# A change to a kernel

A Trainium2 kernel in raw Bass for eight cores. Each change is traced through the code before it is run; then its result is given, and at the end why.

## The inputs

From the reference program:

~~~python
D_MODEL = 1024
BATCH = 8
SEQ = 4096
DEPTH = 2
N_MEM = 256
HEAD_DIM = 64
MIX_HEADS = 12
MIX_WIDTH = MIX_HEADS * HEAD_DIM
MEM_HEADS = 4
MEM_WIDTH = MEM_HEADS * HEAD_DIM
CAT_WIDTH = MIX_WIDTH + MEM_WIDTH
D_FF = 2816
CONV_WIDTH = 4
LRU_C = 8.0
BLOCK_Q = 128
NORM_EPS = 1e-6
F32 = jnp.float32
kernel_name = "hybrid_rglru_fox_macaron_memxattn"
def setup_inputs(seed: int = 0) -> dict:
    key = jax.random.key(seed)
    ks = iter(jax.random.split(key, 40))
    n_lru = (DEPTH + 1) // 2
    n_fox = DEPTH // 2
    def nrm(shape, fan_in):
        return jax.random.normal(next(ks), shape, F32) * (fan_in ** -0.5)
    def gain(shape):
        return 1.0 + 0.1 * jax.random.normal(next(ks), shape, F32)
    def small(shape, s=0.1):
        return s * jax.random.normal(next(ks), shape, F32)
    x = jax.random.normal(next(ks), (BATCH, SEQ, D_MODEL), F32)
    mem = jax.random.normal(next(ks), (BATCH, N_MEM, D_MODEL), F32)
    u = jax.random.uniform(next(ks), (n_lru, MIX_WIDTH), F32, minval=0.9, maxval=0.999)
    a0 = u ** (1.0 / LRU_C)
    lru_lambda = jnp.log(a0) - jnp.log1p(-a0)
    return {
        "x": x,
        "mem": mem,
        "mem_norm_g": gain((D_MODEL,)),
        "mem_w_kv": nrm((D_MODEL, 2 * MEM_WIDTH), D_MODEL),
        "mem_k_norm_g": gain((HEAD_DIM,)),
        "ffn1_norm_g": gain((DEPTH, D_MODEL)),
        "ffn1_w_in": nrm((DEPTH, D_MODEL, 2 * D_FF), D_MODEL),
        "ffn1_w_out": nrm((DEPTH, D_FF, D_MODEL), D_FF),
        "mix_norm_g": gain((DEPTH, D_MODEL)),
        "mix_w_out": nrm((DEPTH, CAT_WIDTH, D_MODEL), CAT_WIDTH),
        "memq_norm_g": gain((DEPTH, HEAD_DIM)),
        "ffn2_norm_g": gain((DEPTH, D_MODEL)),
        "ffn2_w_in": nrm((DEPTH, D_MODEL, 2 * D_FF), D_MODEL),
        "ffn2_w_out": nrm((DEPTH, D_FF, D_MODEL), D_FF),
        "lru_w_in": nrm((n_lru, D_MODEL, 2 * MIX_WIDTH + MEM_WIDTH), D_MODEL),
        "lru_conv_w": nrm((n_lru, CONV_WIDTH, MIX_WIDTH), CONV_WIDTH),
        "lru_conv_b": small((n_lru, MIX_WIDTH), 0.01),
        "lru_w_rg": nrm((n_lru, MIX_HEADS, HEAD_DIM, HEAD_DIM), HEAD_DIM),
        "lru_b_rg": small((n_lru, MIX_WIDTH)),
        "lru_w_ig": nrm((n_lru, MIX_HEADS, HEAD_DIM, HEAD_DIM), HEAD_DIM),
        "lru_b_ig": small((n_lru, MIX_WIDTH)),
        "lru_lambda": lru_lambda,
        "fox_w_in": nrm((n_fox, D_MODEL, 3 * MIX_WIDTH + MIX_HEADS + MEM_WIDTH), D_MODEL),
        "fox_b_f": jax.random.uniform(next(ks), (n_fox, MIX_HEADS), F32, minval=1.0, maxval=6.0),
        "fox_q_norm_g": gain((n_fox, HEAD_DIM)),
        "fox_k_norm_g": gain((n_fox, HEAD_DIM)),
    }
~~~

## The kernel

This version passes the check below. Parts that the changes do not touch are left out, as marked.

~~~python
import contextlib
import itertools
import numpy as np
import concourse.bass as bass
import concourse.mybir as mybir
from concourse.bass_utils import run_bass_kernel_spmd
F32 = mybir.dt.float32
BF16 = mybir.dt.bfloat16
AF = mybir.ActivationFunctionType
ALU = mybir.AluOpType
D = 1024
S = 4096
DFF = 2816
NMEM = 256
HD = 64
MIXW = 768
KC = D // 128
FC = DFF // 128
EPS = 1e-6
S_TILES = S // 512
TT = 512
HALF = 0.5
class Buf:
    __slots__ = ("ap", "lw", "rd", "name", "al", "n")
    def __init__(self, ap, name=""):
        self.ap = ap if isinstance(ap, bass.AP) else ap[:]
        self.lw = None
        self.rd = {}
        self.name = name
        self.al = ()
class Q:
    def __init__(self, name, sem, is_pe=False):
        self.name = name
        self.sem = sem
        self.is_pe = is_pe
        self.count = 0
        self.prog = []
        self.waited = {}
        self.dma_sems = []
        self.dma_vals = []
        self.dma_toks = []
        self.dma_next = 0
        self.t = 0.0
LAT = 0.12
class FW:
    def __init__(self, nc, stack, n_dma_sems):
# ... lines 47 to 50 left out
        for name, is_pe in (("pe", True), ("act", False), ("dve", False), ("pool", False), ("sp", False)):
            sem = stack.enter_context(nc.semaphore(f"prog_{name}"))
            self.q[name] = Q(name, sem, is_pe)
        for name, n in n_dma_sems.items():
            q = self.q[name]
            for i in range(n):
                q.dma_sems.append(stack.enter_context(nc.semaphore(f"dma_{name}_{i}")))
                q.dma_vals.append(0)
                q.dma_toks.append(None)
    def _tokens(self, reads, writes):
        for b in reads:
            if b.lw is not None:
# ... lines 63 to 66 left out
        for b in writes:
# ... lines 68 to 70 left out
            for o in b.al:
                if o.lw is not None:
                    yield o.lw
                yield from o.rd.values()
    def ready(self, reads, writes):
        t = 0.0
        for tok in self._tokens(reads, writes):
            if tok[3] > t:
                t = tok[3]
        return t + LAT
    def _deps(self, q, reads, writes, extra=()):
        deps = {}
        t = 0.0
# ... lines 84 to 89 left out
        for k, (sem, val, owner, _) in deps.items():
# ... lines 91 to 96 left out
        return t
    def op(self, qname, fn, reads=(), writes=(), signal=True, cost=0.3):
        q = self.q[qname]
        t = self._deps(q, reads, writes)
        q.t = max(q.t, t) + cost
        if signal:
            q.count += 1
            tok = (q.sem, q.count, q, q.t)
        else:
            tok = (q.sem, q.count + 1, q, q.t)
        q.prog.append(("op", fn, signal))
        for b in writes:
            b.lw = tok
            b.rd = {}
        for b in reads:
            b.rd[q.name] = tok
    def dma(self, qname, out_ap, in_ap, reads=(), writes=(), nbytes=0):
        q = self.q[qname]
        i = q.dma_next
        q.dma_next = (i + 1) % len(q.dma_sems)
        sem = q.dma_sems[i]
        cur = q.dma_vals[i]
        extra = [q.dma_toks[i]] if cur > 0 else []
        t = self._deps(q, reads, writes, extra)
        q.t = max(q.t, t) + 0.06
        self.dma_free = max(self.dma_free, q.t) + nbytes / 250e3
        q.dma_vals[i] = cur + 16
        tok = (sem, cur + 16, None, self.dma_free + 2.0)
        q.dma_toks[i] = tok
        q.prog.append(("dma", out_ap, in_ap, sem))
        for b in writes:
            b.lw = tok
            b.rd = {}
        for b in reads:
            b.rd[("dma", id(sem))] = tok
    def finish(self):
        for name in ("sp", "act", "pool"):
            q = self.q[name]
            for sem, val in zip(q.dma_sems, q.dma_vals):
                if val > 0 and q.waited.get(id(sem), 0) < val:
                    q.prog.append(("wait", sem, val))
    def replay(self, qname, eng):
        q = self.q[qname]
        for item in q.prog:
            if item[0] == "wait":
                eng.wait_ge(item[1], item[2])
            elif item[0] == "op":
                inst = item[1](eng)
                if item[2]:
                    inst.then_inc(q.sem, 1)
            else:
                eng.dma_start(out=item[1], in_=item[2]).then_inc(item[3], 16)
class Ring:
    def __init__(self, bufs):
        self.bufs = bufs
        self.i = 0
        self.held = None
        self.pend = []
    def next(self):
        while True:
            b = self.bufs[self.i]
            self.i = (self.i + 1) % len(self.bufs)
            if b is not self.held:
                return b
WT_ELEMS = 2048
def weight_specs():
    sp = []
    for L in range(2):
        for nm, src_in, src_out in (("f1", "ffn1_w_in", "ffn1_w_out"), ("f2", "ffn2_w_in", "ffn2_w_out")):
            for g in range(DFF // 256):
                sp.append(((nm + "i", L, "g", g), src_in, L, g * 256, 256, 0, 8))
                sp.append(((nm + "i", L, "u", g), src_in, L, DFF + g * 256, 256, 0, 8))
            for oc in range(8):
                sp.append(((nm + "o", L, oc, 0), src_out, L, oc * 128, 128, 0, 11))
                sp.append(((nm + "o", L, oc, 1), src_out, L, oc * 128, 128, 11, 11))
        for g in range(4):
            sp.append((("mo", L, g), "mix_w_out", L, g * 256, 256, 0, 8))
    for g in range(7):
        sp.append((("mi", 0, g), "lru_w_in", 0, g * 256, 256, 0, 8))
    for g in range(6):
        sp.append((("mi", 1, g), "fox_w_in", 0, g * 256, 256, 0, 8))
    for g in range(3):
        sp.append((("mv", g), "fox_w_in", 0, 1536 + g * 256, 256, 0, 8))
    sp.append((("mf",), "fox_w_in", 0, 2304, 12, 0, 8))
    sp.append((("mq",), "fox_w_in", 0, 2316, 256, 0, 8))
    for g in range(2):
        sp.append((("kv", g), "mem_w_kv", None, g * 256, 256, 0, 8))
    sp.append((("gates",), None, None, 0, 128, 0, 12))
    return sp
def pack_weights(inp):
    sp = weight_specs()
    out = np.zeros((len(sp), 128, WT_ELEMS), np.float32)
    for i, (key, src, L, c0, ncols, k0, nk) in enumerate(sp):
        if key[0] == "gates":
            for c in range(6):
                for j, nm in ((0, "lru_w_rg"), (1, "lru_w_ig")):
                    blk = inp[nm][0]
                    o = (2 * c + j) * 128
                    out[i, 0:64, o:o + 64] = blk[2 * c]
                    out[i, 64:128, o + 64:o + 128] = blk[2 * c + 1]
            continue
        W = inp[src]
        if L is not None:
            W = W[L]
        Wr = W.reshape(W.shape[0] // 128, 128, W.shape[1])
        t = Wr[k0:k0 + nk, :, c0:c0 + ncols]
        out[i, :, :nk * ncols] = np.transpose(t, (1, 0, 2)).reshape(128, nk * ncols)
    return out
def vec_cols():
    cols = {}
    n = 0
    for L in range(2):
        for nm in ("ffn1_norm_g", "mix_norm_g", "ffn2_norm_g"):
            cols[(nm, L)] = n
            n += 8
    for nm, w in (("mem_norm_g", 8), ("mem_k_norm_g", 1), (("memq_norm_g", 0), 1), (("memq_norm_g", 1), 1),
                  ("conv_w", 24), ("conv_b", 6), ("b_rg", 6), ("b_ig", 6), ("lam", 6), ("b_f", 1),
                  ("fox_q_g", 1), ("fox_k_g", 1)):
        cols[nm] = n
        n += w
    cols["_n"] = n
    return cols
def pack_vecs(inp):
    cols = vec_cols()
    v = np.zeros((128, cols["_n"]), np.float32)
    def fm(a):
        return a.reshape(-1, 128).T
    for L in range(2):
        for nm in ("ffn1_norm_g", "mix_norm_g", "ffn2_norm_g"):
            v[:, cols[(nm, L)]:cols[(nm, L)] + 8] = fm(inp[nm][L])
    v[:, cols["mem_norm_g"]:cols["mem_norm_g"] + 8] = fm(inp["mem_norm_g"])
    rep = lambda a: np.concatenate([a, a])
    v[:, cols["mem_k_norm_g"]] = rep(inp["mem_k_norm_g"])
    for L in range(2):
        v[:, cols[("memq_norm_g", L)]] = rep(inp["memq_norm_g"][L])
    for tap in range(4):
        v[:, cols["conv_w"] + tap * 6: cols["conv_w"] + tap * 6 + 6] = fm(inp["lru_conv_w"][0, tap])
    v[:, cols["conv_b"]:cols["conv_b"] + 6] = fm(inp["lru_conv_b"][0])
    v[:, cols["b_rg"]:cols["b_rg"] + 6] = fm(inp["lru_b_rg"][0])
    v[:, cols["b_ig"]:cols["b_ig"] + 6] = fm(inp["lru_b_ig"][0])
    v[:, cols["lam"]:cols["lam"] + 6] = fm(inp["lru_lambda"][0])
    v[0:12, cols["b_f"]] = inp["fox_b_f"][0]
    v[:, cols["fox_q_g"]] = rep(inp["fox_q_norm_g"][0])
    v[:, cols["fox_k_g"]] = rep(inp["fox_k_norm_g"][0])
    return v
NEG = -240000.0
CB = {"ones": 0, "blk": 128, "ident": 256, "tri": 384, "sel": 512, "_n": 524}
def make_consts():
    cb = np.zeros((128, CB["_n"]), np.float32)
    cb[:, 0:128] = 1.0
    cb[0:64, 128:192] = 1.0
    cb[64:128, 192:256] = 1.0
    cb[:, 256:384] = np.eye(128, dtype=np.float32)
    cb[:, 384:512] = np.where(np.arange(128)[:, None] <= np.arange(128)[None, :], 0.0, NEG)
    for j in range(3):
        for h in range(12):
            cb[32 * j + h, 512 + h] = 1.0
    return {"constb": cb, "ident": np.eye(128, dtype=np.float32)}
def need(rd=(), wr=(), eng="pe"):
    return (eng, rd, wr)
class Prog:
    def __init__(self):
        self.stack = contextlib.ExitStack()
        nc = self.nc = bass.Bass("TRN2", target_bir_lowering=False, dynamic_dma_scratch_size=4096)
        self.fw = FW(nc, self.stack, {"sp": 16, "act": 8, "pool": 8})
        self.vc = vec_cols()
        self.widx = {k[0]: i for i, k in enumerate(weight_specs())}
        self.wspec = {k[0]: k for k in weight_specs()}
        nW = len(self.widx)
        dt = nc.dram_tensor
        self.x_d = dt("x", [8, 128, S], F32, kind="ExternalInput").ap()
        self.mem_d = dt("mem", [8, 128, NMEM], F32, kind="ExternalInput").ap()
        self.wts_d = dt("wts", [nW, 128, WT_ELEMS], F32, kind="ExternalInput").ap()
        self.vecs_d = dt("vecs", [128, self.vc["_n"]], F32, kind="ExternalInput").ap()
        self.constb_d = dt("constb", [128, CB["_n"]], F32, kind="ExternalInput").ap()
        self.ident_d = dt("ident", [128, 128], F32, kind="ExternalInput").ap()
        self.out_d = dt("out", [8, 128, S], F32, kind="ExternalOutput").ap()
        self.kc_d = dt("kcache", [6, 128, S], BF16, kind="Internal").ap()
        self.vc_d = dt("vcache", [6, 128, S // 128, 192], BF16, kind="Internal").ap()
        self.wbf_d = dt("wbf16", [nW, 128, WT_ELEMS], BF16, kind="Internal").ap()
        self.wconv = {}
        self.kc_bufs = {}
        self.vc_bufs = {}
        self._alloc()
        self._consts()
        self._run()
        self.fw.finish()
        self._emit()
    def sb(self, name, shape, dtype):
        return self.stack.enter_context(self.nc.sbuf_tensor("sb_" + name, shape, dtype))
    def bufs(self, name, n, shape, dtype):
        return [Buf(self.sb(f"{name}{i}", shape, dtype), f"{name}{i}") for i in range(n)]
    def _arena(self, plans):
        size = max(sum(-(-w // 32) * 32 for *_, w in p) for p in plans)
        self.sb("slab", [128, size // 4], F32)
        base = self.nc.sbuf_base - size
        placed = []
        for p in plans:
            off = base
            for name, shape, dtype, w in p:
                t = self.nc.alloc_sbuf_tensor_at("sb_" + name, shape, dtype, offset=off)
                placed.append((name, Buf(t, name), off, off + w))
                off += -(-w // 32) * 32
        for name, b, lo, hi in placed:
            b.al = tuple(o for _, o, l2, h2 in placed if o is not b and l2 < hi and lo < h2)
        return {name: b for name, b, _, _ in placed}
    def _alloc(self):
        nc = self.nc
        sb = self.sb
        B = Buf
        self.ident = B(sb("ident", [128, 128], F32))
        self.constb = B(sb("constb", [128, CB["_n"]], BF16))
        self.ones12 = B(sb("ones12", [128, 128], F32))
        self.vecs = B(sb("vecs", [128, self.vc["_n"]], F32))
        self.cL = B(sb("cL", [128, 24], F32))
        self.misc = B(sb("misc", [128, 8], F32))
        self.h = []
        for i in range(3):
            t = sb(f"hT{i}_", [128, 8, TT], F32)
            self.h.append([B(t[:, k, :], f"h{i}_{k}") for k in range(8)])
            self.h[-1][0].n = t
        self.ht = [hh[0].n for hh in self.h]
        self.rstd = self.bufs("rstd", 3, [128, TT], F32)
        self.xnF = []
        for i in range(2):
            xn = sb(f"xnF{i}_", [128, 8, TT], BF16)
            self.xnF.append([B(xn[:, k, :], f"xnF{i}_{k}") for k in range(8)])
        act = sb("act", [128, FC, TT], BF16)
        self.act = [B(act[:, k, :], f"act{k}") for k in range(FC)]
        cat = sb("cat", [128, 8, TT], BF16)
        self.cat = [B(cat[:, k, :], f"cat{k}") for k in range(8)]
        self.wF = Ring(self.bufs("wF", 5, [128, WT_ELEMS], BF16))
        self.wM = Ring(self.bufs("wM", 3, [128, WT_ELEMS], BF16))
        self.fth = Ring(self.bufs("fth", 3, [128, TT], F32))
        self.fsq = Ring(self.bufs("fsq", 2, [128, TT], BF16))
        self.msq = Ring(self.bufs("msq", 3, [128, TT], BF16))
        self.mrs = Ring(self.bufs("mrs", 2, [128, TT], F32))
        self.mkT = B(sb("mkT", [128, 2, NMEM], BF16), "mkT")
        self.mv = B(sb("mv", [128, 4, 192], BF16), "mv")
        self.hstate = self.bufs("hstate", 6, [128, 1], F32)
        self.tail = self.bufs("tail", 6, [128, 4], F32)
        self.cumT = B(sb("cumT", [128, 2], F32), "cumT")
        self.bias = B(sb("bias", [128, S // 128, 12], F32), "bias")
        qmn = sb("qmn", [128, 2, TT], BF16)
        self.qmn = [B(qmn[:, c, :], f"qmn{c}") for c in range(2)]
        self.pr = Ring(self.bufs("p", 6, [128, TT], BF16))
        xn = [(f"xnM{k}", [128, TT], BF16, 1024) for k in range(8)]
        lru = xn + [(f"xbr{c}", [128, TT + 4], F32, 4 * (TT + 4)) for c in range(6)]
        lru += [(f"lt{i}", [128, TT], F32, 2048) for i in range(12)]
        lru += [(f"xcb{i}", [128, TT], BF16, 1024) for i in range(6)]
        lru += [(f"gu{i}", [128, TT], F32, 2048) for i in range(3)]
        fox = [(f"osc{i}", [128, TT], F32, 2048) for i in range(2)]
        fox += [(f"cq{i}", [128, TT], F32, 2048) for i in range(2)]
        fox += [(f"kst{i}", [128, 1024], BF16, 2048) for i in range(3)]
        fox += [(f"vst{i}", [128, 8, 192], BF16, 3072) for i in range(3)]
        fox += [("vtok", [128, 6, 4, 192], BF16, 9216)]
        fox += [(f"qT{c}", [128, TT], BF16, 1024) for c in range(6)]
        fox += [(f"kT{c}", [128, TT], BF16, 1024) for c in range(6)]
        fox += [(f"eq{i}", [128, TT], F32, 2048) for i in range(2)]
        fox += [(f"tm{i}", [128, TT], F32, 2048) for i in range(3)]
        fox += [("cum", [128, TT], F32, 2048), ("chl", [128, TT], BF16, 1024)]
        a = self._arena([lru, fox])
        self.a = a
        self.xnM = [a[f"xnM{k}"] for k in range(8)]
        ring = lambda nm, n: Ring([a[f"{nm}{i}"] for i in range(n)])
        self.lt = [a[f"lt{i}"] for i in range(12)]
        self.xcb = [a[f"xcb{c}"] for c in range(6)]
        self.gu = ring("gu", 3)
        self.kst = ring("kst", 3)
        self.vst = ring("vst", 3)
        self.tm = ring("tm", 3)
        ps = [Buf(self.stack.enter_context(nc.psum_tensor(f"ps{i}", [128, 512], F32)), f"ps{i}") for i in range(8)]
        self.pF = Ring(ps[0:3])
        self.pS = Ring(ps[3:6])
        self.pO = Ring(ps[6:8])
    def vcol(self, key, off=0, p1=128):
        c = self.vc[key] + off
        return self.vecs.ap[0:p1, c:c + 1]
    def cb(self, nm, w=128):
        return self.constb.ap[:, CB[nm]:CB[nm] + w]
    def wtile(self, key, ring):
        fw = self.fw
        _, src, L, c0, ncols, k0, nk = self.wspec[key]
        n = nk * ncols
        idx = self.widx[key]
        wb = ring.next()
        if key in self.wconv:
            self.write_back(ring, 0)
            db = self.wconv[key]
            fw.dma("sp", wb.ap[:, 0:n], db.ap, (db,), (wb,), 256 * n)
        else:
            fw.dma("pool", wb.ap[:, 0:n], self.wts_d[idx, :, 0:n], (), (wb,), 512 * n)
            if key[0] != "kv":
                db = Buf(self.wbf_d[idx, :, 0:n], "wd")
                self.wconv[key] = db
                ring.pend.append((db, wb, n))
            self.write_back(ring, 2)
        return wb, wb.ap[:, 0:n].rearrange("p (k n) -> p k n", k=nk)
    def write_back(self, ring, keep):
        while len(ring.pend) > keep:
            db, wb, n = ring.pend.pop(0)
            self.fw.dma("sp", db.ap, wb.ap[:, 0:n], (wb,), (db,), 256 * n)
    def mm(self, ps, out_ap, lhsT, rhs, start, stop, rd, signal=None, cost=None):
        if cost is None:
            n = 1
            for d in out_ap.shape[1:]:
                n *= d
            cost = n / 2400.0 + 0.003
        self.fw.op("pe", lambda e: e.matmul(out_ap, lhsT, rhs, start=start, stop=stop), rd, [ps],
                   stop if signal is None else signal, cost)
    SETS = {"Tanh": ("A",), "Exp": ("A", "B"), "Ln": ("B",), "Sqrt": ("C",)}
    def actf(self, name, func, out_b, in_b, out_ap=None, in_ap=None, more=(), **kw):
        o = out_b.ap if out_ap is None else out_ap
        i = in_b.ap if in_ap is None else in_ap
        fw = self.fw
        sets = self.SETS.get(name, ())
        cost = 0.1 + i.shape[-1] / 1200.0 + 0.093 * sum(isinstance(v, bass.AP) for v in kw.values())
        if sets and fw.act_set not in sets:
            fw.act_set = sets[0]
            cost += 1.3
        fw.op("act", lambda e: e.activation(o, i, func, **kw), (in_b, *more), [out_b], cost=cost)
    def act_(self, func, *a, **kw):
        self.actf({AF.Exp: "Exp", AF.Tanh: "Tanh", AF.Ln: "Ln", AF.Sqrt: "Sqrt"}.get(func, ""), func, *a, **kw)
    def tt(self, eng, out_b, a_b, b_b, op, out_ap=None, a_ap=None, b_ap=None):
        o = out_b.ap if out_ap is None else out_ap
        a = a_b.ap if a_ap is None else a_ap
        b = b_b.ap if b_ap is None else b_ap
        n = o.shape[-1]
        self.fw.op(eng, lambda e: e.tensor_tensor(o, a, b, op), (a_b, b_b), [out_b],
                   cost=(n + 100) / 960.0 if eng == "dve" else 0.3 + n / 460.0)
    def ts(self, eng, out_b, in_b, s1, s2, op0, op1, out_ap=None, in_ap=None, more=()):
        o = out_b.ap if out_ap is None else out_ap
        i = in_b.ap if in_ap is None else in_ap
        if op1 is None:
            fn = lambda e: e.tensor_scalar(o, i, s1, None, op0)
        else:
            fn = lambda e: e.tensor_scalar(o, i, s1, s2, op0, op1)
        self.fw.op(eng, fn, (in_b, *more), [out_b], cost=(o.shape[-1] + 100) / 960.0)
    def stt(self, out_b, in0_b, scalar, in1_b, op0, op1, out_ap=None, in0_ap=None, in1_ap=None, more=()):
        o = out_b.ap if out_ap is None else out_ap
        a = in0_b.ap if in0_ap is None else in0_ap
        b = in1_b.ap if in1_ap is None else in1_ap
        self.fw.op("dve", lambda e: e.scalar_tensor_tensor(o, a, scalar, b, op0, op1), (in0_b, in1_b, *more),
                   [out_b], cost=(o.shape[-1] + (100 if isinstance(scalar, float) else 180)) / 960.0)
    def copy(self, eng, out_b, in_b, out_ap=None, in_ap=None):
        o = out_b.ap if out_ap is None else out_ap
        i = in_b.ap if in_ap is None else in_ap
        if eng == "act":
            fn = lambda e: e.copy(o, i)
        else:
            fn = lambda e: e.tensor_copy(o, i)
        n = o.shape[-1]
        cost = {"act": 0.1 + n / 1200.0, "dve": (n + 100) / 960.0, "pool": 0.3 + n / 900.0}[eng]
        self.fw.op(eng, fn, [in_b], [out_b], cost=cost)
    def rstd_from(self, ps, out_b, width, n=TT):
        self.act_(AF.Ln, out_b, ps, out_ap=out_b.ap[:, 0:n], in_ap=ps.ap[:, 0:n], bias=self.misc.ap[:, 0:1],
                  scale=1.0 / width, more=(self.misc,))
        self.act_(AF.Exp, out_b, out_b, out_ap=out_b.ap[:, 0:n], in_ap=out_b.ap[:, 0:n], scale=-0.5)
    def ssq(self, src, sqring, ps, k, n=TT):
        sq = sqring.next()
        self.act_(AF.Square, sq, src, out_ap=sq.ap[:, 0:n], in_ap=src.ap[:, 0:n])
        def add():
            yield need((sq,), (ps,) if k == 0 else ())
            self.mm(ps, ps.ap[:, 0:n], self.cb("ones"), sq.ap[:, 0:n], k == 0, k == 7, (sq, self.constb), True)
        return add()
    def norm_apply(self, src, gkey, rstd, dst, n=TT):
        for k in range(8):
            yield need((src[k], rstd), (dst[k],), "dve")
            self.stt(dst[k], src[k], self.vcol(gkey, k), rstd, ALU.mult, ALU.mult, out_ap=dst[k].ap[:, 0:n],
                     in0_ap=src[k].ap[:, 0:n], in1_ap=rstd.ap[:, 0:n], more=(self.vecs,))
    def headnorms(self, items, n=TT):
        sqs = []
        for ps, *_ in items:
            sq = self.msq.next()
            self.act_(AF.Square, sq, ps, out_ap=sq.ap[:, 0:n], in_ap=ps.ap[:, 0:n])
            sqs.append(sq)
        pns = []
        for sq in sqs:
            pn = self.pO.next()
            yield need((sq,), (pn,))
            self.mm(pn, pn.ap[:, 0:n], self.cb("blk"), sq.ap[:, 0:n], True, True, (sq, self.constb))
            pns.append(pn)
        rs = []
        for pn in pns:
            r = self.mrs.next()
            self.act_(AF.Ln, r, pn, out_ap=r.ap[:, 0:n], in_ap=pn.ap[:, 0:n], bias=self.misc.ap[:, 0:1],
                      scale=1.0 / HD, more=(self.misc,))
            rs.append(r)
        for r in rs:
            self.act_(AF.Exp, r, r, out_ap=r.ap[:, 0:n], in_ap=r.ap[:, 0:n], scale=-0.5)
        for (ps, gkey, out_b, out_ap), r in zip(items, rs):
            self.stt(out_b, ps, self.vcol(gkey), r, ALU.mult, ALU.mult, out_ap=out_ap, in0_ap=ps.ap[:, 0:n],
                     in1_ap=r.ap[:, 0:n], more=(self.vecs,))
    def load_x(self, t):
        i = t % 3
        self.fw.dma("sp", self.ht[i][:], self.x_d[:, :, t * TT:(t + 1) * TT].rearrange("k p s -> p k s"),
                    (), self.h[i], 4 * 128 * 8 * TT)
    def pre(self, task, dst):
        _, t, L, nm, mode = task
        h = self.h[t % 3]
        rstd = self.rstd[t % 3]
        if mode == "first":
            ps = self.pS.held = self.pS.next()
            for k in range(8):
                self.act_(AF.Square, dst[k], h[k])
                if k % 2:
                    yield need((dst[k],), (ps,) if k == 1 else ())
                    for kk in (k - 1, k):
                        self.mm(ps, ps.ap, self.cb("ones"), dst[kk].ap, kk == 0, kk == 7, (dst[kk], self.constb), True)
            self.pS.held = None
            self.rstd_from(ps, rstd, D)
        yield from self.norm_apply(h, ("ffn1_norm_g" if nm == "f1" else "ffn2_norm_g", L), rstd, dst)
    def ffn(self, task, xn, nxt, then=None):
        name, t, L, nm, mode = task
        h = self.h[t % 3]
        for g in range(DFF // 256):
            wg_b, wg = self.wtile((nm + "i", L, "g", g), self.wF)
            wu_b, wu = self.wtile((nm + "i", L, "u", g), self.wF)
            for fc in range(2):
                f = g * 2 + fc
                sl = slice(fc * 128, (fc + 1) * 128)
                pg = self.pF.next()
                pu = self.pF.next()
                for wb, w, p in ((wg_b, wg, pg), (wu_b, wu, pu)):
                    yield need((wb, xn[0]), (p,))
                    for k in range(8):
                        if k and k % 4 == 0:
                            yield need()
                        self.mm(p, p.ap, w[:, k, sl], xn[k].ap, k == 0, k == 7, (wb, xn[k]))
                    if p is pg:
                        th = self.fth.next()
                        self.act_(AF.Tanh, th, pg, scale=0.5)
                        self.stt(th, th, 1.0, pg, ALU.add, ALU.mult)
                    else:
                        self.tt("dve", self.act[f], th, pu, ALU.mult)
                    if self.left is not None:
                        left, self.left = self.left, None
# ... lines 534 to 541 left out
        prep = None
        for oc in range(8):
            py = py_ring.next()
            for half in range(2):
                wb, w = self.wtile((nm + "o", L, oc, half), self.wF)
                yield need((wb, self.act[half * 11 + 10]), (py,))
                for k in range(11):
                    if k and k % 4 == 0:
                        yield need()
                    kk = half * 11 + k
                    self.mm(py, py.ap, w[:, k, :], self.act[kk].ap, kk == 0, kk == FC - 1, (wb, self.act[kk]))
                if half == 1 and late is not None:
                    yield from late
# ... lines 555 to 571 left out
        def end():
            if late is not None:
                yield from late
                self.rstd_from(pss, self.rstd[t % 3], D)
            self.done.add(name)
# ... lines 577 to 579 left out
        _, _, L, nm, mode = tasks[0]
# ... lines 581 to 647 left out
        def end():
            if mode != "last":
                while late:
                    yield from late.pop(0)
                for i in range(2):
                    self.rstd_from(pss[i], self.rstd[tasks[i][1] % 3], D)
                self.pS.held = None
            for task in tasks:
                self.done.add(task[0])
# ... lines 657 to 671 left out
        before = {"C1": "B", "C2": "C1", "E": "D"}
# ... lines 673 to 677 left out
        def pre(job, side):
            for i, t in enumerate(job[1:]):
                yield from self.pre(((job[0], t), t) + kinds[job[0]], self.xnF[side + i])
# ... lines 681 to 700 left out
            def nxt():
                if j + 1 == len(jobs):
                    return ()
                job2 = jobs[j + 1]
                if job2[0] in before and any((before[job2[0]], t) not in self.done for t in job2[1:]):
                    return None
                if job2 == ("A", 3) or job2[0] == "A" and self.pS.held is not None:
                    return None
                return pre(job2, side2)
# ... lines 710 to 727 left out
        for kind, t in order:
# ... lines 729 to 731 left out
    def proj(self, wb, w, sl, n0=0):
        ps = self.pS.next()
        yield need((wb, *self.xnM), (ps,))
        for k in range(8):
            self.mm(ps, ps.ap, w[:, k, sl], self.xnM[k].ap, k == 0, k == 7, (wb, self.xnM[k]))
        return ps
    def memory(self):
        fw = self.fw
# ... lines 740 to 742 left out
        ps = self.pO.next()
# ... lines 744 to 751 left out
        items = []
# ... lines 753 to 770 left out
    def finalize(self, c, s0, s1):
        rec = self.mrs.next()
        self.act_(AF.Ln, rec, s0, out_ap=rec.ap[0:64, :], in_ap=s0.ap[64:128, :])
        self.act_(AF.Ln, rec, s1, out_ap=rec.ap[64:128, :], in_ap=s1.ap[0:64, :])
        self.act_(AF.Exp, rec, rec, scale=-1.0)
        for s, p in ((s0, slice(0, 64)), (s1, slice(64, 128))):
            self.tt("dve", self.cat[c], s, rec, ALU.mult, out_ap=self.cat[c].ap[p, :], a_ap=s.ap[p, :],
                    b_ap=rec.ap[p, :])
    LAP = 2
    def pairs(self, steps, banks):
        pend = []
        n = len(steps)
        for j in range(n + self.LAP):
            if j < n:
                pend.append((yield from steps[j][0]()))
            if j >= self.LAP:
                i = j - self.LAP
                yield need(pend[i], banks if i == 0 else ())
                steps[i][1](pend[i], i == 0, i == n - 1)
# ... lines 790 to 808 left out
                def values(p, first, last, nch=nch, c=c, banks=banks):
                    for h2 in range(2):
                        self.mm(banks[h2], banks[h2].ap, self.mv.ap[:, 2 * nch + c, 64 * h2:64 * h2 + 128],
                                p[h2].ap, first, last, (self.mv, p[h2]), True)
# ... lines 813 to 815 left out
    def out_proj(self, t, L):
# ... lines 817 to 833 left out
        self.rstd_from(pss, self.rstd[t % 3], D)
    def lru(self, t):
        fw = self.fw
        a = self.a
# ... lines 838 to 843 left out
        def conv(c):
            acc[c] = self.lt[c]
            self.ts("dve", acc[c], xbr[c], self.vcol("conv_w", c), self.vcol("conv_b", c), ALU.mult, ALU.add,
                    in_ap=xbr[c].ap[:, 0:TT], more=(self.vecs,))
            for tap in range(1, 4):
                yield need((), (), "dve")
                self.stt(acc[c], xbr[c], self.vcol("conv_w", tap * 6 + c), acc[c], ALU.mult, ALU.add,
                         in0_ap=xbr[c].ap[:, tap:tap + TT], more=(self.vecs,))
            xcb[c] = self.xcb[c]
            self.copy("act", xcb[c], acc[c])
# ... lines 854 to 862 left out
        wb, w = self.wtile(("mi", 0, 6), self.wM)
        items = []
# ... lines 865 to 870 left out
        def gelu(g):
            wb, w = self.wtile(("mi", 0, g), self.wM)
            for fc in range(2):
                c = 2 * g + fc - 6
                ps = yield from self.proj(wb, w, sl[fc])
                u = self.gu.next()
                self.act_(AF.Square, u, ps)
                self.ts("dve", u, u, 0.044715, 1.0, ALU.mult, ALU.add)
                self.tt("dve", u, u, ps, ALU.mult)
                self.act_(AF.Tanh, u, u, scale=0.7978845608028654)
                self.stt(self.cat[c], u, 1.0, ps, ALU.add, ALU.mult)
        tr, ti, m = {}, {}, {}
        tr_ap = [xbr[c].ap[:, 0:TT] for c in range(6)]
        for half in range(2):
# ... lines 885 to 901 left out
            for c in cs:
                self.act_(AF.Sqrt, m[c], m[c], scale=-0.0625, bias=self.misc.ap[:, 1:2], more=(self.misc,))
            for c in cs:
                yield need((ti[c], m[c]), (), "dve")
                self.tt("dve", ti[c], ti[c], m[c], ALU.mult)
                hst = self.hstate[c]
                fw.op("dve", lambda e, o=acc[c], x0=tr_ap[c], x1=ti[c], hst=hst: e.tensor_tensor_scan(
                    o.ap, x0, x1.ap, hst.ap, ALU.mult, ALU.add), (tr[c], ti[c], hst), [acc[c]], cost=1.25)
                self.copy("pool", hst, acc[c], in_ap=acc[c].ap[:, TT - 1:TT])
                yield need((acc[c],), (), "dve")
                self.tt("dve", self.cat[c], acc[c], self.cat[c], ALU.mult)
        yield from self.out_proj(t, 0)
    def forget(self, t):
        fw = self.fw
        a = self.a
        cum, cr, cmid, chl = a["cum"], self.tm.next(), self.msq.next(), a["chl"]
        p = slice(0, 12)
        if t > 0:
            dg = self.mrs.next()
            self.ts("dve", dg, self.ident, self.cumT.ap[p, 0:1], None, ALU.mult, None, out_ap=dg.ap[p, 0:12],
                    in_ap=self.ident.ap[p, 0:12], more=(self.cumT,))
            pb = self.pO.next()
            yield need((dg,), (pb,))
            self.mm(pb, pb.ap[:, 0:12], self.ones12.ap[p, 0:128], dg.ap[p, 0:12], True, True, (dg, self.ones12))
            o = self.bias.ap[:, 0:4 * t, :]
            b = pb.ap[:, 0:12].unsqueeze(1).broadcast_to([128, 4 * t, 12])
            fw.op("dve", lambda e: e.tensor_tensor(o, o, b, ALU.add), (self.bias, pb), [self.bias],
                  cost=0.15 + t * 0.05)
        wb, w = self.wtile(("mf",), self.wM)
        ps = self.pS.next()
        yield need((wb, *self.xnM), (ps,))
        for k in range(8):
            self.mm(ps, ps.ap[p, :], w[:, k, 0:12], self.xnM[k].ap, k == 0, k == 7, (wb, self.xnM[k]))
        lf = self.mrs.next()
        self.act_(AF.Exp, lf, ps, out_ap=lf.ap[p, :], in_ap=ps.ap[p, :], scale=-1.0, bias=self.misc.ap[p, 2:3],
                  more=(self.misc,))
        self.act_(AF.Ln, lf, lf, out_ap=lf.ap[p, :], in_ap=lf.ap[p, :], bias=self.ones12.ap[p, 0:1],
                  more=(self.ones12,))
        fw.op("dve", lambda e: e.tensor_tensor_scan(cum.ap[p, :], self.ones12.ap[p, 0:1].broadcast_to([12, TT]), lf.ap[p, :], 0.0, ALU.mult,
                                                     ALU.subtract), (lf, self.ones12), [cum], cost=1.1)
        self.copy("pool", self.cumT, cum, out_ap=self.cumT.ap[p, 0:1], in_ap=cum.ap[p, TT - 1:TT])
        fw.op("dve", lambda e: e.memset(chl.ap[0:96, :], 0.0), writes=[chl], cost=0.6)
        self.copy("dve", chl, cum, out_ap=chl.ap[0:12, :], in_ap=cum.ap[p, :])
        self.tt("dve", cr, cum, chl, ALU.subtract, out_ap=cr.ap[p, :], a_ap=cum.ap[p, :], b_ap=chl.ap[0:12, :])
        self.copy("dve", cmid, cr, out_ap=cmid.ap[p, :], in_ap=cr.ap[p, :])
        self.copy("act", chl, cmid, out_ap=chl.ap[32:44, :], in_ap=cmid.ap[p, :])
        self.tt("dve", chl, cr, cmid, ALU.subtract, out_ap=chl.ap[64:76, :], a_ap=cr.ap[p, :], b_ap=cmid.ap[p, :])
        for tc in range(4):
            tp = self.pS.next()
            yield need((cum,), (tp,))
            fw.op("pe", lambda e, tp=tp, tc=tc: e.transpose(tp.ap[:, 0:12], cum.ap[p, tc * 128:(tc + 1) * 128],
                                                           self.ident.ap[p, 0:12]),
                  (cum, self.ident), [tp], cost=0.1)
            self.ts("dve", self.bias, tp, -1.0, None, ALU.mult, None, out_ap=self.bias.ap[:, 4 * t + tc, :],
                    in_ap=tp.ap[:, 0:12])
    def fox(self, t):
        fw = self.fw
        a = self.a
        sl = (slice(0, 128), slice(128, 256))
        yield from self.norm_apply(self.h[t % 3], ("mix_norm_g", 1), self.rstd[t % 3], self.xnM)
        vtok = a["vtok"]
        fw.op("pool", lambda e: e.memset(vtok.ap[:, :, :, 64:128], 1.0), writes=[vtok], cost=1.5)
        yield from self.forget(t)
        for g in range(6):
            wb, w = self.wtile(("mi", 1, g), self.wM)
            items = []
            for fc in range(2):
                oc = 2 * g + fc
                ps = yield from self.proj(wb, w, sl[fc])
                out = a[f"qT{oc}"] if oc < 6 else a[f"kT{oc - 6}"]
                items.append((ps, "fox_q_g" if oc < 6 else "fox_k_g", out, out.ap))
            yield from self.headnorms(items)
        for c in range(6):
            kb = Buf(self.kc_d[c, :, t * TT:(t + 1) * TT], f"kc{c}_{t}")
            self.kc_bufs[(c, t)] = kb
        for g in range(3):
            wb, w = self.wtile(("mv", g), self.wM)
            for tc in range(4):
                ps = self.pS.next()
                yield need((wb,), (ps,))
                for k in range(8):
                    self.mm(ps, ps.ap[:, 0:256], self.xnM[k].ap[:, tc * 128:(tc + 1) * 128], w[:, k, :], k == 0,
                            k == 7, (wb, self.xnM[k]))
                pv = ps.ap[:, 0:256].rearrange("p (c h d) -> p c h d", c=2, h=2)
                for h2 in range(2):
                    self.copy("act" if h2 else "dve", vtok, ps, in_ap=pv[:, :, h2, :],
                              out_ap=vtok.ap[:, 2 * g:2 * g + 2, tc, 128 * h2:128 * h2 + 64])
        wb, w = self.wtile(("mq",), self.wM)
        items = []
        for c in range(2):
            ps = yield from self.proj(wb, w, sl[c])
            items.append((ps, ("memq_norm_g", 1), self.qmn[c], self.qmn[c].ap))
        yield from self.headnorms(items)
        if t + 1 < S_TILES:
            for c in range(6):
                kb = self.kc_bufs[(c, t)]
                fw.dma("act", kb.ap, a[f"kT{c}"].ap, (a[f"kT{c}"],), (kb,), 2 * 128 * TT)
            for c in range(6):
                vb = Buf(self.vc_d[c, :, 4 * t:4 * t + 4, :], f"vc{c}_{t}")
                self.vc_bufs[(c, t)] = vb
                fw.dma("act", vb.ap, vtok.ap[:, c], (vtok,), (vb,), 3 * 128 * TT)
        yield from self.cross(1)
        chl = a["chl"]
        def prep(c):
            for h2 in range(2):
                i = h2
                pb = self.pS.next()
                yield need((chl,), (pb,))
                h = 2 * c + h2
                sel = self.constb.ap[0:96, CB["sel"] + h:CB["sel"] + h + 1].broadcast_to([96, 128])
                self.mm(pb, pb.ap, sel, chl.ap[0:96, :], True, True, (chl, self.constb))
                if t > 0:
                    self.act_(AF.Exp, a[f"eq{i}"], pb)
                self.copy("act", a[f"cq{i}"], pb)
        def load(c, kb0, wk):
            kbuf = self.kst.next()
            vbuf = self.vst.next()
            tiles = range(kb0 // TT, (kb0 + wk) // TT)
            fw.dma("sp", kbuf.ap[:, 0:wk], self.kc_d[c, :, kb0:kb0 + wk], [self.kc_bufs[(c, i)] for i in tiles],
                   [kbuf], 256 * wk)
            fw.dma("sp", vbuf.ap[:, 0:wk // 128, :], self.vc_d[c, :, kb0 // 128:(kb0 + wk) // 128, :],
                   [self.vc_bufs[(c, i)] for i in tiles], [vbuf], 384 * wk)
            return kbuf, vbuf
        kv = {}
        def off_steps(c, banks):
            steps = []
            for kc in range(4 * t):
                def scores(kc=kc):
# ... lines 1030 to 1033 left out
                    k8 = kc % 8
                    ss = (self.pS.next(), self.pS.next())
                    q = a[f"qT{c}"]
                    yield need((kbuf, q), ss)
                    for h2 in range(2):
                        b = slice(64 * h2, 64 * h2 + 64)
                        self.mm(ss[h2], ss[h2].ap, kbuf.ap[b, k8 * 128:(k8 + 1) * 128], q.ap[b, :], True, True,
                                (kbuf, q), cost=0.21 if h2 == 0 else 0.02)
                    out = []
                    for h2 in range(2):
                        p = self.pr.next()
                        self.act_(AF.Exp, p, ss[h2], scale=0.125,
                                  bias=self.bias.ap[:, kc, 2 * c + h2:2 * c + h2 + 1], more=(self.bias,))
                        out.append(p)
                    return out
                def values(p, first, last, kc=kc):
                    _, vbuf = kv[(c, kc // 8 * 1024)]
                    for h2 in range(2):
                        self.mm(banks[h2], banks[h2].ap, vbuf.ap[:, kc % 8, 64 * h2:64 * h2 + 128],
                                p[h2].ap, first, last, (vbuf, p[h2]), True)
                steps.append((scores, values))
# ... lines 1055 to 1081 left out
                def values(p, first, last, d=d, q0=q0):
                    for h2 in range(2):
                        self.mm(banks[h2], banks[h2].ap[:, q0:TT],
                                vtok.ap[:, c, d, 64 * h2:64 * h2 + 128], p[h2].ap[:, q0:TT], first,
                                last, (vtok, p[h2]), True)
# ... lines 1087 to 1108 left out
        fw = self.fw
# ... lines 1110 to 1119 left out
        self.act_(AF.Exp, t, self.vecs, out_ap=t.ap[:, 0:6], in_ap=self.vecs.ap[:, v["lam"]:v["lam"] + 6], scale=-1.0)
        self.act_(AF.Ln, t, t, out_ap=t.ap[:, 0:6], in_ap=t.ap[:, 0:6], bias=self.ones12.ap[:, 0:1],
                  more=(self.ones12,))
# ... lines 1123 to 1131 left out
        fw = self.fw
# ... lines 1133 to 1138 left out
        def advance(i):
            wait[i] = next(streams[i], None)
            live[i] = wait[i] is not None
        def when(i):
            if not live[i]:
                return None
            if wait[i][0] == "dep":
                if wait[i][1] not in self.done:
                    return None
                advance(i)
                return when(i)
            eng, rd, wr = wait[i]
            return max(fw.ready(rd, wr), 0.0 if eng == "pe" else fw.q[eng].t)
# ... lines 1152 to 1167 left out
        fw = self.fw
        with nc.Block() as block:
            @block.tensor
            def _(e):
                fw.replay("pe", e)
            @block.scalar
            def _(e):
                fw.replay("act", e)
            @block.vector
            def _(e):
                fw.replay("dve", e)
            @block.gpsimd
            def _(e):
                fw.replay("pool", e)
            @block.sync
            def _(e):
                fw.replay("sp", e)
        self.stack.close()
_CACHE = {}
def host_inputs(inp):
    c = make_consts()
    return {"wts": pack_weights(inp), "vecs": pack_vecs(inp), "constb": c["constb"], "ident": c["ident"]}
def feature_major(a):
    return np.ascontiguousarray(a.T.reshape(8, 128, a.shape[0]), dtype=np.float32)
# ... lines 1192 to 1205 left out
    return np.ascontiguousarray(np.stack(outs, axis=0))
~~~

## The check

Each version is built for the chip and then run in the instruction-level simulator with its race detector on. The run must end, and the outputs must be finite and agree with the reference within bounds. A version can fail by a data race, a semaphore race, a deadlock, NaN or inf, wrong values, a read of memory that it has not written, or a refusal by the build. The simulator fills memory that was never written with NaN and refuses most reads of bytes that still belong to an earlier tile.

## Change 1, to the kernel above

~~~diff
--- before.py
+++ after.py
@@ -182,11 +182,18 @@
     for g in range(2):
         sp.append((("kv", g), "mem_w_kv", None, g * 256, 256, 0, 8))
     sp.append((("gates",), None, None, 0, 128, 0, 12))
+    sp.append((("spread",), None, None, 0, 128, 0, 12))
     return sp
 def pack_weights(inp):
     sp = weight_specs()
     out = np.zeros((len(sp), 128, WT_ELEMS), np.float32)
     for i, (key, src, L, c0, ncols, k0, nk) in enumerate(sp):
+        if key[0] == "spread":
+            for oc in range(12):
+                for r in (2 * oc, 32 + 2 * oc):
+                    out[i, r, oc * 128:oc * 128 + 64] = 1.0
+                    out[i, r + 1, oc * 128 + 64:oc * 128 + 128] = 1.0
+            continue
         if key[0] == "gates":
             for c in range(6):
                 for j, nm in ((0, "lru_w_rg"), (1, "lru_w_ig")):
@@ -240,7 +247,7 @@
     v[:, cols["fox_k_g"]] = rep(inp["fox_k_norm_g"][0])
     return v
 NEG = -240000.0
-CB = {"ones": 0, "blk": 128, "ident": 256, "tri": 384, "sel": 512, "_n": 524}
+CB = {"ones": 0, "blk": 128, "ident": 256, "tri": 384, "sel": 512, "row": 524, "_n": 570}
 def make_consts():
     cb = np.zeros((128, CB["_n"]), np.float32)
     cb[:, 0:128] = 1.0
@@ -251,7 +258,9 @@
     for j in range(3):
         for h in range(12):
             cb[32 * j + h, 512 + h] = 1.0
-    return {"constb": cb, "ident": np.eye(128, dtype=np.float32)}
+    cb[0:64, CB["row"] + 22] = 1.0
+    cb[64:128, CB["row"] + 23] = 1.0
+    return {"constb": cb, "ident": np.eye(128, 16, dtype=np.float32)}
 def need(rd=(), wr=(), eng="pe"):
     return (eng, rd, wr)
 class Prog:
@@ -269,7 +278,7 @@
         self.wts_d = dt("wts", [nW, 128, WT_ELEMS], F32, kind="ExternalInput").ap()
         self.vecs_d = dt("vecs", [128, self.vc["_n"]], F32, kind="ExternalInput").ap()
         self.constb_d = dt("constb", [128, CB["_n"]], F32, kind="ExternalInput").ap()
-        self.ident_d = dt("ident", [128, 128], F32, kind="ExternalInput").ap()
+        self.ident_d = dt("ident", [128, 16], F32, kind="ExternalInput").ap()
         self.out_d = dt("out", [8, 128, S], F32, kind="ExternalOutput").ap()
         self.kc_d = dt("kcache", [6, 128, S], BF16, kind="Internal").ap()
         self.vc_d = dt("vcache", [6, 128, S // 128, 192], BF16, kind="Internal").ap()
@@ -294,6 +303,9 @@
         for p in plans:
             off = base
             for name, shape, dtype, w in p:
+                if shape is None:
+                    off += w
+                    continue
                 t = self.nc.alloc_sbuf_tensor_at("sb_" + name, shape, dtype, offset=off)
                 placed.append((name, Buf(t, name), off, off + w))
                 off += -(-w // 32) * 32
@@ -304,7 +316,7 @@
         nc = self.nc
         sb = self.sb
         B = Buf
-        self.ident = B(sb("ident", [128, 128], F32))
+        self.ident = B(sb("ident", [128, 16], F32))
         self.constb = B(sb("constb", [128, CB["_n"]], BF16))
         self.ones12 = B(sb("ones12", [128, 128], F32))
         self.vecs = B(sb("vecs", [128, self.vc["_n"]], F32))
@@ -347,15 +359,17 @@
         lru += [(f"gu{i}", [128, TT], F32, 2048) for i in range(3)]
         fox = [(f"osc{i}", [128, TT], F32, 2048) for i in range(2)]
         fox += [(f"cq{i}", [128, TT], F32, 2048) for i in range(2)]
-        fox += [(f"kst{i}", [128, 1024], BF16, 2048) for i in range(3)]
-        fox += [(f"vst{i}", [128, 8, 192], BF16, 3072) for i in range(3)]
         fox += [("vtok", [128, 6, 4, 192], BF16, 9216)]
         fox += [(f"qT{c}", [128, TT], BF16, 1024) for c in range(6)]
         fox += [(f"kT{c}", [128, TT], BF16, 1024) for c in range(6)]
+        fox += [("cum", [128, TT], F32, 2048), ("chl", [128, TT], BF16, 1024), ("rhl", [128, TT], BF16, 1024)]
+        skip = sum(w for *_, w in fox)
+        fox += [(f"kst{i}", [128, 1024], BF16, 2048) for i in range(3)]
+        fox += [(f"vst{i}", [128, 8, 192], BF16, 3072) for i in range(3)]
         fox += [(f"eq{i}", [128, TT], F32, 2048) for i in range(2)]
-        fox += [(f"tm{i}", [128, TT], F32, 2048) for i in range(3)]
-        fox += [("cum", [128, TT], F32, 2048), ("chl", [128, TT], BF16, 1024)]
-        a = self._arena([lru, fox])
+        fox += [(f"tm{i}", [128, TT], F32, 2048) for i in range(2)]
+        raw = [("", None, None, skip)] + [(f"raw{i}", [128, TT], F32, 2048) for i in range(12)]
+        a = self._arena([lru, fox, raw])
         self.a = a
         self.xnM = [a[f"xnM{k}"] for k in range(8)]
         ring = lambda nm, n: Ring([a[f"{nm}{i}"] for i in range(n)])
@@ -364,7 +378,7 @@
         self.gu = ring("gu", 3)
         self.kst = ring("kst", 3)
         self.vst = ring("vst", 3)
-        self.tm = ring("tm", 3)
+        self.tm = ring("tm", 2)
         ps = [Buf(self.stack.enter_context(nc.psum_tensor(f"ps{i}", [128, 512], F32)), f"ps{i}") for i in range(8)]
         self.pF = Ring(ps[0:3])
         self.pS = Ring(ps[3:6])
@@ -487,6 +501,10 @@
         for (ps, gkey, out_b, out_ap), r in zip(items, rs):
             self.stt(out_b, ps, self.vcol(gkey), r, ALU.mult, ALU.mult, out_ap=out_ap, in0_ap=ps.ap[:, 0:n],
                      in1_ap=r.ap[:, 0:n], more=(self.vecs,))
+    def head_squares(self, rows, sq, oc):
+        yield need((sq,), (rows,) if oc == 0 else ())
+        i = CB["row"] + 22 - 2 * oc
+        self.mm(rows, rows.ap[0:24, :], self.constb.ap[:, i:i + 24], sq.ap, oc == 0, oc == 11, (sq, self.constb), True)
     def load_x(self, t):
         i = t % 3
         self.fw.dma("sp", self.ht[i][:], self.x_d[:, :, t * TT:(t + 1) * TT].rearrange("k p s -> p k s"),
@@ -962,15 +980,29 @@
         vtok = a["vtok"]
         fw.op("pool", lambda e: e.memset(vtok.ap[:, :, :, 64:128], 1.0), writes=[vtok], cost=1.5)
         yield from self.forget(t)
+        rows = self.pO.next()
+        raw = [a[f"raw{i}"] for i in range(12)]
+        add = None
         for g in range(6):
             wb, w = self.wtile(("mi", 1, g), self.wM)
-            items = []
             for fc in range(2):
                 oc = 2 * g + fc
                 ps = yield from self.proj(wb, w, sl[fc])
-                out = a[f"qT{oc}"] if oc < 6 else a[f"kT{oc - 6}"]
-                items.append((ps, "fox_q_g" if oc < 6 else "fox_k_g", out, out.ap))
-            yield from self.headnorms(items)
+                sq = self.msq.next()
+                self.act_(AF.Square, sq, ps)
+                self.copy("dve", raw[oc], ps)
+                if add is not None:
+                    yield from add
+                add = self.head_squares(rows, sq, oc)
+        yield from add
+        rr, rhl = self.mrs.next(), a["rhl"]
+        p24 = slice(0, 24)
+        self.act_(AF.Ln, rr, rows, out_ap=rr.ap[p24, :], in_ap=rows.ap[p24, :], bias=self.misc.ap[p24, 0:1],
+                  scale=1.0 / HD, more=(self.misc,))
+        self.act_(AF.Exp, rr, rr, out_ap=rr.ap[p24, :], in_ap=rr.ap[p24, :], scale=-0.5)
+        fw.op("dve", lambda e: e.memset(rhl.ap[0:64, :], 0.0), writes=[rhl], cost=0.4)
+        self.copy("dve", rhl, rr, out_ap=rhl.ap[p24, :], in_ap=rr.ap[p24, :])
+        self.tt("dve", rhl, rr, rhl, ALU.subtract, out_ap=rhl.ap[32:56, :], a_ap=rr.ap[p24, :], b_ap=rhl.ap[p24, :])
         for c in range(6):
             kb = Buf(self.kc_d[c, :, t * TT:(t + 1) * TT], f"kc{c}_{t}")
             self.kc_bufs[(c, t)] = kb
@@ -986,6 +1018,14 @@
                 for h2 in range(2):
                     self.copy("act" if h2 else "dve", vtok, ps, in_ap=pv[:, :, h2, :],
                               out_ap=vtok.ap[:, 2 * g:2 * g + 2, tc, 128 * h2:128 * h2 + 64])
+        wb, w = self.wtile(("spread",), self.wM)
+        for oc in (0, 6, 1, 7, 2, 8, 3, 9, 4, 10, 5, 11):
+            ps = self.pS.next()
+            yield need((wb, rhl), (ps,))
+            self.mm(ps, ps.ap, w[0:64, oc, :], rhl.ap[0:64, :], True, True, (wb, rhl))
+            out = a[f"qT{oc}"] if oc < 6 else a[f"kT{oc - 6}"]
+            self.stt(out, raw[oc], self.vcol("fox_q_g" if oc < 6 else "fox_k_g"), ps, ALU.mult, ALU.mult,
+                     more=(self.vecs,))
         wb, w = self.wtile(("mq",), self.wM)
         items = []
         for c in range(2):
~~~

### Trace

1. The hunks, in order.
- `weight_specs`/`pack_weights`: new weight tile `("spread",)`, nk=12, ncols=128, with ones at rows 2oc, 2oc+1, 32+2oc, 33+2oc.
- `CB`: 46 new columns from `"row"`=524; `_n`=570; ones at columns 546 and 547; `ident` becomes `np.eye(128, 16)`.
- `ident_d` and `self.ident` shrink to [128, 16].
- `_arena`: an entry with shape None advances `off`.
- The `fox` plan is reordered, `rhl` is added, `tm` goes from 3 to 2, and a third plan `raw` holds 12 fp32 tiles after `skip`.
- `head_squares`: matmuls accumulating into `rows.ap[0:24]`.
- `fox`: the `headnorms` call is replaced by a Square on act and a copy on dve out of `ps`; `rows` comes from `pO`; `rr` and `rhl` are computed.
- `fox`: 12 spread matmuls into `pS`, then `stt` into `qT`/`kT`.

2. The bodies of `_deps` and `_tokens` are partly left out, as are `_consts`, `_run` and `diag_steps`.

3. Do the constants give the right sums? For oc=0, i=546 and the slice is 546:570, so local column 0 holds ones on partitions 0..63 and local column 1 on 64..127. For oc=5, i=536, and the ones sit at local columns 10 and 11. For oc=11, i=524, and they sit at 22 and 23. The slice never goes below 524, so it stays clear of `sel` (512..523), and never goes above 570. Row 2oc+h receives the sum of squares of head h, and the other rows receive zero. `start` is oc==0 and `stop` is oc==11. No `pO.next()` is printed between `rows = self.pO.next()` and the `Ln` that reads it, because `proj` uses `pS`. The indexing holds.

4. Is the spread right? `w[0:64, oc, :]` has ones in rows 2oc and 32+2oc for columns 0:64, and in the next rows for columns 64:128. The highest row is 32+22+1=55. `rhl[0:24]` holds the bf16 high part and `rhl[32:56]` the remainder. Rows 24..31 and 56..63 are written by `memset(rhl.ap[0:64, :], 0.0)`. The subtract reads `rr[0:24]` and `rhl[0:24]`, both starting at partition 0, which meets the same-start rule for two SBUF inputs. `rr[24:128]` is never read. The final `stt` computes raw × gain × rstd with one PSUM input and an SBUF scalar starting at partition 0. n=1536 fits `WT_ELEMS`=2048. The arithmetic matches the old head norm.

5. `ident` at 16 columns: the printed reads are `ident.ap[p, 0:12]` in `forget`, which lie inside the tile. The mask identity comes from `constb`. This closes for the printed code.

6. Arena layout. `skip` = osc 4096 + cq 4096 + vtok 9216 + qT 6144 + kT 6144 + cum 2048 + chl 1024 + rhl 1024 = 33792.
- Plan `raw` ends at 33792 + 24576 = 58368.
- Plan `fox` ends at 33792 + 6144 + 9216 + 4096 + 4096 = 57344.
- Plan `lru` is 8192 + 6×2080 + 24576 + 6144 + 6144 = 57536.
- The old fox plan was also 57344, so the old slab was 57536 and the new one is 58368, 832 bytes more.
- `ident` gives back 448 bytes and `constb` takes 92 more, so net growth is about 476 bytes, a small amount.

7. Does `raw` overlap anything live? It starts at 33792. `xnM` occupies 0..8192, and `vtok` 8192..17408 is clear of `xnM`. `qT`, `kT`, `chl` and `rhl` all lie below 33792. `raw` aliases `kst`, `vst`, `eq`, `tm` and the `lru` tiles, and `_tokens` yields `o.lw` and `o.rd` for every alias `o in b.al` of a written buffer. The `cr` tile from `tm` is used in `forget`, before the raw copies. `kst` loads come after the spread `stt` reads and wait through the alias list. With `tm` at two slots, reuse is ordered by the write tokens; its users in `diag_steps` are not printed.

8. Ring `msq` has three slots. `add` for oc is drained after the Square of oc+1, so at most two `sq` tiles are live. The reader is issued before its slot returns at oc+3, so the write-after-read token exists.

9. The new pair on `ps`:
`self.act_(AF.Square, sq, ps)` followed by `self.copy("dve", raw[oc], ps)`.
Both read the whole [128, 512] fp32 bank, one on ScalarE and one on VectorE. What does each wait on?
- The Square reads `ps` and writes `sq`. It waits on `ps.lw` (the k==7 matmul of `proj`) and on earlier users of `sq`.
- The copy reads `ps` and writes `raw[oc]`. It waits on the same `ps.lw` and on the users of `raw[oc]` and its aliases.
- No buffer links the two. `op` stores a read as `b.rd[q.name] = tok`, and the printed read branch of `_tokens` opens with `b.lw`.

For oc=0, alias tokens from act belong to instructions before the Square, so they do not cover it. For oc=6 and oc=11 the same holds. Both engines are released by one `prog_pe` value. The Trainium skill, "PSUM — Partial Sum Buffer", states that ScalarE and VectorE on one bank and quadrant at once raise `PSUM_COLLISION`, reads against reads included.

10. What ordered these accesses before? In `headnorms` the dve read of `ps` also reads `r`, which derives from `sq` through `pn`, so it followed the act Square by data. `gelu` and `ffn` chain the same way through `u` and `th`. The removed call took that chain with it.

11. Test against the V projection: `self.copy("act" if h2 else "dve", vtok, ps, ...)` also reads one bank from two engines. Both copies write the single Buf `vtok`, so the act copy depends on `vtok.lw` from the dve copy, and the two are serialised by a write-after-write wait. The new pair writes `sq` and `raw[oc]`, which are different Bufs, so that wait does not arise. Lines 63 to 66 of `_tokens` are left out. `Buf` carries no PSUM flag among its slots (`ap, lw, rd, name, al, n`), and no printed line orders one reader of a bank after another. The suspicion stands.

12. Remaining banks. `rows` is read only by act after the stop matmul. Each spread `ps` is read only by dve, and the next PE write waits on `ps.rd`. The `kcache` stores follow the `kT` writes through `kT.lw`.

13. Weighing. The indices, the coverage of `rhl`, the operands and the aliasing close. The open fault is the unordered ScalarE and VectorE read of one `pS` bank, which has no ordering on any schedule and is met at oc=0 of the first `fox` call. The version is expected to build and then stop in the race detector on a PSUM bank conflict. The unprinted lines of `_tokens` leave some room for a pass.

Verdict before the run: it fails with a data race (chance of passing: 30 in 100).

### Result

The version failed with a data race.

~~~text
PsumBankConflict: PSUM bank conflict (core 0): DVE READ(ps3) and the earlier Activation READ(ps3) both use PSUM bank 3, partitions 0-31, and nothing orders them: the earlier instruction is Activation instruction #546 and engine DVE is only synchronized with Activation instructions through #545.
Prior Instruction I-34035 : ACT Activation out=[dt.bfloat16@sb_msq2_set:[[512, 128], [1, 512]]] in=[dt.float32@ps3_set:[[512, 128], [1, 512]], 0, 1, 0] func=ActivationFunctionType.Square  update:S[prog_act]++1
Current Instruction I-46172 : DVE TensorCopy out=[dt.float32@sb_raw0_108_set:[[512, 128], [1, 512]]] in=[dt.float32@ps3_set:[[512, 128], [1, 512]]]  update:S[prog_dve]++1
~~~

## Trying a fix

Step 9 found this fault. Activation instruction #546 is the Square reading `ps3` into `msq2`; the DVE TensorCopy reads the same bank 3 into `raw0`, synchronized only through #545. A repair must order the two or leave one reader; squaring `raw[oc]` leaves only DVE.

~~~diff
--- before.py
+++ after.py
@@ -990,6 +990,6 @@
                 ps = yield from self.proj(wb, w, sl[fc])
                 sq = self.msq.next()
-                self.act_(AF.Square, sq, ps)
                 self.copy("dve", raw[oc], ps)
+                self.act_(AF.Square, sq, raw[oc])
                 if add is not None:
                     yield from add
~~~

With the patch only DVE reads the projection bank; the Square waits for the copy through `raw[oc].lw` and takes the same fp32 values. Bank reuse by PE waits for the DVE read, and later writers of aliased tiles wait for the Square. No tile or space is added. The remaining risk is a hidden second fault, in the two-slot `tm` ring or in unprinted uses of `pO`; a pass is likely. Chance of passing: 86 in 100.

The patched version passed the check.

The pass confirms that this pair was the only fault the check finds, on the simulator alone; the patched version was not run on a chip. It cures the fault: DVE is the bank's single reader. The Square now waits for `raw[oc]`. The rule never allowed the two reads of the bank to overlap, so this order gives up nothing that was allowed, and the rest of the change is kept. The V projection's two readers remain ordered through `vtok` and need no mending.

## Why change 1 failed

The deciding rule is in the Trainium skill, "PSUM — Partial Sum Buffer": two engines may not use one bank and quadrant at once, two reads included. Before the change, the chain through `sq`, `pn` and `r` inside `headnorms` kept the two reads apart. A chip can be harmed too, since nothing keeps the two reads apart in time: by the same page, overlapping reads raise `PSUM_COLLISION` and mostly return wrong data.

The trace in hindsight. Step 9 decided it, with step 10 naming the lost chain and step 11 setting aside the `vtok` pair. Step 6 is false on the old layout. The old `fox` plan held three `tm` tiles and no `rhl`, so it took 58368 bytes rather than 57344, and the old slab was already 58368. The slab does not grow by 832 bytes, and with 448 given back by `ident` and 92 taken by `constb` the change frees about 356 bytes instead of adding 476. The slip did not bear on the verdict. Step 11 rested partly on the left-out lines of `_tokens`; the message settles that they gave the copy no wait on the Square. Steps 5 and 7 covered printed code only, since `_consts` and `diag_steps` are left out in whole or in part. The patched version keeps the 16-column `ident`, the two-slot `tm` and the arena of 58368 bytes, and passes with them. The trace named no second fault, and the run of the patched version showed none.

To carry over. When a change makes two engines use one PSUM bank in the same quadrant, reads included, look for the buffer or wait that orders the two accesses, because a tracker that keys on writes may leave two readers unordered. When the change removes a helper, list the data chain inside it that ordered those readers before.
